# A change to a kernel

A Trainium2 kernel in raw Bass. Each change is traced through the code before it is run; then its result is given, and at the end why.

## The inputs

From the reference program:

~~~python
D_MODEL = 1024
BATCH = 1
SEQ = 1024
DEPTH = 2
DEC_BATCH = 8
DEC_SEQ = 8
PAST_LEN = 256
PAGE_SIZE = 128
N_A_LAYERS = DEPTH // 2
N_B_LAYERS = DEPTH - N_A_LAYERS
D_FF = 4 * D_MODEL
EPS = 1e-6
A_HEADS = 8
A_DK = D_MODEL // A_HEADS
A_DV = D_MODEL // A_HEADS
A_QK_W = A_HEADS * A_DK
A_V_W = A_HEADS * A_DV
A_CONV = 4
A_CHUNK = 64
A_CONV_W = 2 * A_QK_W + A_V_W
A_IN_W = A_CONV_W + A_V_W + 2 * A_HEADS
B_HEADS = 8
B_HD = D_MODEL // (2 * B_HEADS)
B_QK_W = B_HEADS * 2 * B_HD
B_V_W = B_HEADS * 2 * B_HD
ROPE_THETA = 500000.0
ROT_DIM = B_HD // 4
Q_BLOCK = 128
kernel_name = "yoco_gdn_diffattn_step"
~~~

The reference program's inputs, by name, type and shape:

~~~text
x_prompt: float32 [1, 1024, 1024]
x_sample: float32 [8, 8, 1024]
cache_k: float32 [20, 128, 8, 2, 64]
cache_v: float32 [20, 128, 8, 128]
page_table: int32 [8, 2]
state_delta: float32 [1, 8, 8, 128, 128]
state_conv: float32 [1, 8, 3, 3072]
ln_mix: float32 [2, 1024]
ln_mlp: float32 [2, 1024]
w_up: float32 [2, 1024, 4096]
w_down: float32 [2, 4096, 1024]
w_in_a: float32 [1, 1024, 4112]
conv_a: float32 [1, 4, 3072]
a_log: float32 [1, 8]
dt_bias: float32 [1, 8]
o_norm_a: float32 [1, 128]
w_out_a: float32 [1, 1024, 1024]
ln_kv: float32 [1024]
w_kv: float32 [1024, 2048]
k_norm: float32 [64]
w_q_b: float32 [1, 1024, 1024]
q_norm_b: float32 [1, 64]
lam_q1: float32 [1, 64]
lam_k1: float32 [1, 64]
lam_q2: float32 [1, 64]
lam_k2: float32 [1, 64]
subln_b: float32 [1, 128]
w_out_b: float32 [1, 1024, 1024]
~~~

## The kernel

This version passes the check below. Parts that the changes do not touch are left out, as marked.

~~~python
import math
import numpy as np
import concourse.bass as bass
from concourse import mybir
F32 = mybir.dt.float32
F32R = mybir.dt.float32r
BF16 = mybir.dt.bfloat16
I32 = mybir.dt.int32
ALU = mybir.AluOpType
ACT = mybir.ActivationFunctionType
AX = mybir.AxisListType
ds = bass.ds
P = 128
D = 1024
KC = D // P
SEQ = 1024
NB, NQ = 8, 8
NS = NB * NQ
T = SEQ + NS
GRP = 364
TP = 3 * GRP
WIDTH = [GRP, GRP, T - 2 * GRP]
H = 8
# ... lines 24 to 26 left out
TAPS = 4
CONVW = 3 * D
U = SEQ // P + 1
UW = U * P
NG = 3
GW = 3 * P
LV = 7
HB = P // 2
B_HD = 64
# ... lines 36 to 41 left out
NEG = -1e30
def causal_mask():
    j, i = np.arange(P)[:, None], np.arange(P)[None, :]
    prompt = (i >= j).astype(np.float32)
    sample = ((i >= j) & (i // NQ == j // NQ)).astype(np.float32)
    return np.stack([prompt, prompt, prompt, sample], 1)
def level_masks():
    j, i = (np.arange(P) % HB)[:, None], np.arange(HB)[None, :]
    out = []
    for l in range(LV - 1):
        b = 1 << l
        out.append(-((i // (2 * b) == j // (2 * b)) & (i % (2 * b) >= b) & (j % (2 * b) < b)).astype(np.float32))
    out.append((i == j).astype(np.float32))
    return np.stack(out, 1)
# ... lines 56 to 67 left out
        self.sem, self.per = nc.alloc_semaphore(name), per
    def at(self, i, k=None):
        v = i * self.per + (self.per if k is None else k)
        return max(v, 0) if isinstance(v, int) else v
class Slab:
    def __init__(self, n0, per=0, j=0):
        self.args = (n0, per, j)
        self.slot = n0 % 2
        self.n = n0 + per * j
        self.half = n0 // 2 + (per // 2) * j
# ... lines 78 to 80 left out
def program(nc, x_prompt, x_sample, cache_k, cache_v, page_table, state_delta, state_conv,
# ... lines 82 to 87 left out
    class Region:
        def __init__(self, at):
            self.at = at
        def tensor(self, name, shape, dt=F32):
            size = int(np.prod(shape[1:])) * (2 if dt == BF16 else 4)
            t = nc.alloc_sbuf_tensor_at(name, shape, dt, offset=base + self.at)
            self.at += (size + 31) // 32 * 32
            assert self.at <= top, (name, self.at, top)
            return t
    mem = Region(0)
# ... lines 98 to 101 left out
    RAW = [mem.tensor(f"w_raw{s}", [P, KC, P]) for s in range(2)]
# ... lines 103 to 105 left out
    IDENT = mem.tensor("ident", [P, P])
    ONES = mem.tensor("ones", [P, P])
    PAR = mem.tensor("params", [P, 44])
    cw_at = mem.at
    CW = mem.tensor("conv_w", [P, TAPS, 3, H])
    LAM = mem.tensor("lam", [P, 2])
# ... lines 112 to 115 left out
    PS = nc.alloc_psum_tensor("ps", [P, 8, 512], F32)
# ... lines 117 to 121 left out
    def load_slab(sp, s, src, wide=False):
        dst = RAW[s.slot][:, :, :]
        if wide:
            dst = dst.rearrange("p (k a) c -> p k (a c)", a=2)
        sp.wait_ge(w_lo.sem, w_lo.at(s.n - 2))
        sp.dma_start(dst, src).then_inc(w_dma[s.slot], 16)
# ... lines 128 to 134 left out
    def hi_slab(act, s):
        act.wait_ge(w_scaled.sem, w_scaled.at(s.n))
        act.wait_ge(w_used.sem, w_used.at(s.n - 2))
        nc.scalar.activation(WH[s.slot][:, :, :], RAW[s.slot][:, :, :], ACT.Copy).then_inc(w_hi.sem, 1)
    def lo_slab(dve, s):
        dve.wait_ge(w_hi.sem, w_hi.at(s.n))
        nc.vector.tensor_tensor(WL[s.slot][:, :, :], RAW[s.slot][:, :, :], WH[s.slot][:, :, :].bitcast(F32),
                                ALU.subtract).then_inc(w_lo.sem, 1)
    def slab_products(s, bank, xh, xl, ks, chunks, cols=None, first=True, last=True):
# ... lines 144 to 156 left out
    block_stack = block_cm.__enter__()
    mem = Region(work_at)
# ... lines 159 to 165 stand in the diff
    SSC = mem.tensor("sum_sq_token", [P, U])
    DIAG = [mem.tensor(f"diag{i}", [P, P]) for i in range(2)]
    SQ0 = mem.tensor("sq_token", [P, D])
    keep = Region(top - 12288)
    INC = keep.tensor("inc", [P, 4, P])
    LMASK = keep.tensor("level_masks", [P, LV, HB])
    BM = keep.tensor("batch_mask", [NS, NB])
    SCT = keep.tensor("state_conv_t", [P, 3, H, NB, TAPS - 1])
    HSA = keep.tensor("head_scalars_all", [P, H, 6, U])
    HS = keep.tensor("head_scalars", [P, 6, U])
    E8A = keep.tensor("sample_decay_all", [P, H, NB])
    E8 = keep.tensor("sample_decay", [P, NB])
    CWH = keep.tensor("conv_w_head", [P, TAPS, 3])
    TAIL = keep.tensor("conv_tail", [P, 3, 27])
    TAILT = keep.tensor("conv_tail_t", [27, 3, P])
    c_in = nc.alloc_semaphore("constants_in")
    r_in = nc.alloc_semaphore("rows_in")
    x_in = [nc.alloc_semaphore(f"x_in{i}") for i in range(4)]
    s_tr = Steps(nc, "start_transposed")
    s_cp = Steps(nc, "start_copied")
    t_tr = Steps(nc, "xy_transposed")
    t_hi = Steps(nc, "x_hi_and_y_copied_by_scalar")
    t_lo = Steps(nc, "x_lo_and_y_copied_by_vector")
    t_ss = Steps(nc, "x_sum_sq")
    t_dg = Steps(nc, "x_diag")
    t_bc = Steps(nc, "x_sum_bcast")
    l_dv = Steps(nc, "lam_vector")
# ... lines 193 to 236 stand in the diff
                mm = nc.tensor.transpose(PS[:, b + k // 4, (k % 4) * P:(k % 4) * P + w],
                                         XIN[t % 4][0:w, k * P:(k + 1) * P], IDENT[0:w, 0:w])
# ... lines 239 to 257 stand in the diff
        nc.tensor.matmul(PS[:, t // 4, (t % 4) * P:(t % 4) * P + w], ONES[0:w, :], DIAG[t % 2][0:w, 0:w],
                         start=True, stop=True).then_inc(t_bc.sem, 1)
    def exp_ln_set():
        nc.scalar.preload_act_table_set("natural_log_exp_and_others")
    def start_scalar(act):
# ... lines 263 to 269 stand in the diff
            nc.scalar.activation(SQ0[0:w, :], XIN[t % 4][0:w, :], ACT.Square,
                                 accum_out=SSC[0:w, t:t + 1]).then_inc(t_ss.sem, 1)
            act.wait_ge(t_tr.sem, t_tr.at(t))
            b = 4 + 2 * (t % 2)
            for half in range(2):
# ... lines 275 to 299 stand in the diff
            dve.wait_ge(t_bc.sem, t_bc.at(t - 2))
            nc.vector.tensor_scalar(DIAG[t % 2][0:w, 0:w], IDENT[0:w, 0:w], SSC[0:w, t:t + 1], None,
                                    ALU.mult).then_inc(t_dg.sem, 1)
            dve.wait_ge(t_hi.sem, t_hi.at(t))
            b = 4 + 2 * (t % 2)
            for half in range(2):
                c = (slice(None), slice(4 * half, 4 * half + 4), slice(t * P, t * P + w))
# ... lines 307 to 313 stand in the diff
        dve.wait_ge(l_ac.sem, l_ac.at(0))
        nc.vector.tensor_tensor(LSC[:, 6:7], LSC[:, 3:4], LSC[:, 2:3], ALU.subtract).then_inc(l_dv.sem, 1)
# ... lines 316 to 321 stand in the diff
    QKV = [mem.tensor(f"{n}_t", [P, UW]) for n in "qkv"]
    ZS = mem.tensor("z_silu", [P, TP])
    QD = mem.tensor("q_decayed", [P, UW])
    a_lt = mem.at
    LT = mem.tensor("lower_t", [P, U, HB])
    LX = mem.tensor("lower_cross_t", [HB, U, HB])
    a_at = mem.at
# ... lines 329 to 332 left out
    UI = mem.tensor("inverse_t", [P, U, P])
    a_y = mem.at
    YY = mem.tensor("half_product", [P, U, HB])
    mem.at = a_y + UW * 4
    ATT = mem.tensor("attn_t", [P, U, P])
    a_k = mem.at
    KB = mem.tensor("k_scaled", [P, U, P])
    KD = mem.tensor("k_decayed", [P, U, P])
# ... lines 341 to 346 left out
    assert mem.at <= top - 12288, (mem.at, top - 12288)
    SB8 = Region(a_lt).tensor("state_sample", [P, NB, P])
    SQ = Region(a_at).tensor("squares", [P, TP])
    WT = Region(a_t).tensor("w_t", [P, U, P])
    DT = Region(a_u).tensor("decay_t", [P, UW])
# ... lines 352 to 358 stand in the diff
    BAF = mem.tensor("ba_features", [P, TP])
    BA = mem.tensor("ba", [P, U, 16])
    GT = [mem.tensor(f"gate{i}", [P, H, U]) for i in range(4)]
    ADT = mem.tensor("a_log_dt", [P, 2, H])
# ... lines 363 to 427 stand in the diff
        act.wait_ge(g_act.sem, g_act.at(2))
        nc.scalar.activation(GT[2][:, :, :], GT[2][:, :, :], ACT.Exp, scale=-1.0).then_inc(g_act.sem, 1)
# ... lines 430 to 436 stand in the diff
        nc.scalar.activation(HSA[:, :, 5, :], PS[:, 6, 0:U * H].rearrange("p (u h) -> p h u", h=H),
# ... lines 438 to 463 stand in the diff
        dve.wait_ge(g_act.sem, g_act.at(5))
        step(nc.vector.tensor_scalar(GT[0][:, :, :], GT[0][:, :, :], 1.0, None, ALU.add))
        step(nc.vector.reciprocal(HSA[:, :, 1, :], GT[0][:, :, :]))
        step(nc.vector.scalar_tensor_tensor(GT[2][:, :, :], GT[1][:, :, :], 0.0, GT[2][:, :, :], ALU.max, ALU.add))
        step(nc.vector.tensor_tensor(GT[2][:, :, :], GT[2][:, :, :],
                                     ADT[:, 0, :].unsqueeze(2).to_broadcast([P, H, U]), ALU.mult))
        step(nc.vector.tensor_scalar(HSA[:, :, 0, :], GT[2][:, :, :], -1.0, None, ALU.mult))
        nc.vector.memset(HSA[NS:P, :, 0, U - 1:U], 0.0)
# ... lines 472 to 490 stand in the diff
    a_cv = Steps(nc, "conv_taps", TAPS)
# ... lines 492 to 543 left out
    def b3(bank, n=3):
# ... lines 545 to 553 left out
    TI, UC = TU[:, 0], TU[:, 1]
# ... lines 555 to 557 left out
    def load_in(sp, g, s):
        load_slab(sp, in_slab(g, s), w_in_a[0, :, ds(s * D + g * P, P)].rearrange("(k p) c -> p k c", p=P))
# ... lines 560 to 564 left out
    def next_head_loads(sp, g):
        if isinstance(g, int) and g == H - 1:
            proj_a.first_loads(sp)
        else:
# ... lines 569 to 575 stand in the diff
        tails_out(sp, 0)
    def delta_sync(sp, h, g):
        if g is not None:
            load_in(sp, g, 2)
# ... lines 580 to 583 left out
        if g is not None:
            load_in(sp, g, 3)
# ... lines 586 to 673 left out
    def delta_levels_tensor(pe, h):
        def half(r):
            L, G = r // 3 + 1, r % 3
# ... lines 677 to 695 left out
        def join(r):
            L, G = r // 3 + 1, r % 3
# ... lines 698 to 758 left out
    def scan_sample_u(pe, h):
        pe.wait_ge(d_uc.sem, d_uc.at(h, U - 1))
        pe.wait_ge(d_si, 16 * h + 16)
        last = U - 1
# ... lines 763 to 766 left out
        mm = nc.tensor.matmul(PS[:, 3, 0:NS], VB[:, last, :], UI[:, last, 0:NS], start=False, stop=True,
                              skip_group_check=True)
        mm.then_inc(d_pu.sem, 1)
    def scan_sample_o(pe, h):
        last = U - 1
        pe.wait_ge(d_uc.sem, d_uc.at(h, U))
        pe.wait_ge(d_oc.sem, d_oc.at(h, U - 1))
        nc.tensor.transpose(PS[:, 4, 0:P], U8T[:, :], IDENT[:, :]).then_inc(d_pu.sem, 1)
# ... lines 775 to 779 left out
        mm = nc.tensor.matmul(PS[:, 3, 0:NS], U8[:, :], ATT[0:NS, last, 0:NS], start=False, stop=True,
                              skip_group_check=True)
        mm.then_inc(d_po.sem, 1)
    def scan_sample_state(pe, h):
        last = U - 1
# ... lines 785 to 790 left out
    def first_products(pe, n):
        for b in range(3):
            pe.wait_ge(a_ev.sem, a_ev.at(n.n, b + 1) - 4)
            for t, (w, x) in enumerate(((WH, XH), (WH, XL), (WL, XH))):
                nc.tensor.matmul(PS[:, b, 0:GRP], w[n.slot][:, 0, :], x[:, 0, b * GRP:(b + 1) * GRP],
                                 start=t == 0, stop=False)
    def delta_first_window_tensor(pe):
        for s in range(4):
            n = in_slab(0, s)
            pe.wait_ge(w_lo.sem, w_lo.at(n.n))
# ... lines 801 to 806 stand in the diff
                    tail_tensor(pe, 0)
# ... lines 808 to 881 left out
    def delta_main_scalar(act, h, slab):
        act.wait_ge(d_pu.sem, d_pu.at(h, 0))
        for G in range(NG):
            act.wait_ge(d_df.sem, d_df.at(h, G + 1))
            for x in range(3):
                u = 3 * G + x
                ins = nc.scalar.activation(DB[:, cols(u)], DT[:, cols(u)], ACT.Exp, bias=HS[:, 0, u:u + 1])
# ... lines 889 to 895 left out
        for G in range(NG):
# ... lines 897 to 901 left out
            for x in range(3):
                u = 3 * G + x
                ins = nc.scalar.activation(KD[:, u, :], PS[:, G, cols(x)], ACT.Copy, scale=HS[:, 4, u:u + 1])
            ins.then_inc(d_vk.sem, 1)
        for r in range(NR):
            L, G = r // 3 + 1, r % 3
# ... lines 908 to 915 left out
            rows = slice(0, P) if L < LV - 1 else half_rows(1)
            nc.scalar.activation(gc(YY, G, n)[rows], PS[rows, G, 0:n * HB], ACT.Copy).then_inc(d_yc.sem, 1)
            if L == LV - 1:
                for v in range(2):
                    q = half_rows(v)
                    ins = nc.scalar.activation(g3(UI, G)[q, :, hcols(v)], UC[q, 3 * G:3 * G + 3, :], ACT.Copy)
                ins.then_inc(d_dc.sem, 1)
        for G in range(NG):
            act.wait_ge(d_pw.sem, d_pw.at(h, G + 1))
            act.wait_ge(d_py.sem, d_py.at(h))
            nc.scalar.activation(g3(WT, G), b3(G), ACT.Copy, scale=-1.0).then_inc(d_wc.sem, 1)
    def u_scalar(act, h, t):
# ... lines 928 to 932 left out
        nc.scalar.activation(UU[t % 2][:, :], PS[:, 3, 0:P], ACT.Copy, scale=HS[:, 1, t:t + 1]).then_inc(d_uc.sem, 1)
    def sample_u_t_scalar(act, h):
        act.wait_ge(d_pu.sem, d_pu.at(h, U))
        nc.scalar.activation(U8T[:, :], PS[:, 3, 0:P], ACT.Copy).then_inc(d_uc.sem, 1)
    def sample_u_scalar(act, h):
        act.wait_ge(d_pu.sem, d_pu.at(h))
        nc.scalar.activation(U8[:, :], PS[0:NS, 4, 0:P], ACT.Copy, scale=HS[0:NS, 1, U - 1:U]).then_inc(d_uc.sem, 1)
    def o_scalar(act, h, t):
# ... lines 941 to 943 left out
        w = tile_width(t)
# ... lines 945 to 951 stand in the diff
                exp_ln_set()
            elif s == 2:
                act.wait_ge(a_si.sem, a_si.at(0, 1))
                norm_square(act, q_sq, QKV[0][:, 0:TP])
# ... lines 956 to 1030 left out
    def delta_main_vector(dve, h, slab):
        dve.wait_ge(d_pu.sem, d_pu.at(h, 0))
        def differences(G):
            dve.wait_ge(d_pg.sem, d_pg.at(h, G + 1))
            for x in range(3):
                u = 3 * G + x
                ins = nc.vector.tensor_scalar(DT[:, cols(u)], PS[:, G, cols(x)], HS[:, 2, u:u + 1], 0.0,
# ... lines 1038 to 1065 left out
        for r in range(NR):
            L, G = r // 3 + 1, r % 3
# ... lines 1068 to 1112 left out
    def conv_tap(dve, h, g, s, w):
        i = 3 * g + s
        if w == 0:
            dve.wait_ge(a_ev.sem, a_ev.at(4 * g + s))
            if s == 0 and h is not None:
                dve.wait_ge(d_kk.sem, d_kk.at(h))
                dve.wait_ge(d_tk.sem, d_tk.at(h))
        else:
            dve.wait_ge(a_cv.sem, a_cv.at(i, w))
        for out, src in ((QKV[s][:, 0:SEQ], RP[s % 2][:, w:w + SEQ]),
                         (QKV[s][:, SEQ:T].rearrange("p (b q) -> p b q", b=NB), RS[s % 2][:, :, w:w + NQ])):
            if w == 0:
                ins = nc.vector.tensor_scalar(out, src, CWH[:, w, s:s + 1], None, ALU.mult)
            else:
                ins = nc.vector.scalar_tensor_tensor(out, src, CWH[:, w, s:s + 1], out, ALU.mult, ALU.add)
        ins.then_inc(a_cv.sem, 1)
    def evacuate(dve, g, s):
        n = in_slab(g, s).n
        if s == 3:
            dve.wait_ge(o_mu.sem, o_mu.at(g - 1, 1))
            dve.wait_ge(w_used.sem, w_used.at(n))
            for b in range(3):
                c = slice(b * GRP, (b + 1) * GRP)
                nc.vector.tensor_tensor(ZS[:, c], PS[:, b, 0:GRP], RSTD[:, c], ALU.mult).then_inc(a_ev.sem, 1 + b // 2)
            return
        p, q = RP[s % 2], RS[s % 2]
        o = TAPS - 1
        if s == 2:
            dve.wait_ge(a_cv.sem, a_cv.at(3 * g))
        else:
            dve.wait_ge(a_cv.sem, a_cv.at(3 * g - 1))
        nc.vector.tensor_copy(q[:, :, 0:o], SCT[:, s, ds(g, 1), :, :].rearrange("p a b w -> p (a b) w"))
        dve.wait_ge(w_used.sem, w_used.at(n))
        for b in range(2):
            nc.vector.tensor_tensor(p[:, o + b * GRP:o + (b + 1) * GRP], PS[:, b, 0:GRP], RSTD[:, b * GRP:(b + 1) * GRP],
                                    ALU.mult).then_inc(a_ev.sem, 1)
        r = SEQ - 2 * GRP
        nc.vector.tensor_tensor(p[:, o + 2 * GRP:o + SEQ], PS[:, 2, 0:r], RSTD[:, 2 * GRP:SEQ], ALU.mult)
        nc.vector.tensor_tensor(q[:, :, o:o + NQ], PS[:, 2, r:r + NS].rearrange("p (b q) -> p b q", b=NB),
                                RSTD[:, SEQ:T].rearrange("p (b q) -> p b q", b=NB), ALU.mult).then_inc(a_ev.sem, 1)
        dve.wait_ge(a_ev.sem, a_ev.at(n, 3))
        nc.vector.tensor_copy(TAIL[:, s, 0:o], p[:, SEQ:SEQ + o])
        nc.vector.tensor_copy(TAIL[:, s, o:o + NB * o].rearrange("p (b w) -> p b w", b=NB),
                              q[:, :, NQ:NQ + o]).then_inc(a_ev.sem, 1)
    def evacuate_q(dve, g, b):
# ... lines 1158 to 1160 left out
        bank = NEXT_BANK[b]
# ... lines 1162 to 1172 left out
        nc.vector.tensor_tensor(q[:, :, o:o + NQ], PS[:, bank, r:r + NS].rearrange("p (b q) -> p b q", b=NB),
                                RSTD[:, SEQ:T].rearrange("p (b q) -> p b q", b=NB), ALU.mult).then_inc(a_ev.sem, 1)
# ... lines 1175 to 1177 left out
        nc.vector.tensor_copy(TAIL[:, 0, o:o + NB * o].rearrange("p (b w) -> p b w", b=NB),
                              q[:, :, NQ:NQ + o]).then_inc(a_ev.sem, 1)
    def qk_normed(dve, g, s):
        dve.wait_ge(q_ln.sem, q_ln.at(2 * g + s))
        src = QKV[s][:, 0:TP]
        nc.vector.scalar_tensor_tensor(src, src, DH ** -0.5 if s == 0 else 1.0, RN[:, :], ALU.mult,
                                       ALU.mult).then_inc(q_mu.sem, 1)
    def conv_weights(dve, g):
        dve.wait_ge(a_cv.sem, a_cv.at(3 * g - 1))
        nc.vector.tensor_copy(CWH[:, :, :], CW[:, :, :, ds(g, 1)].rearrange("p w s a -> p w (s a)")).then_inc(a_cw.sem, 1)
        dve.wait_ge(a_cw.sem, a_cw.at(g))
    def head_scalars(dve, g):
        nc.vector.tensor_scalar(E8[:, :], E8A[:, ds(g, 1), :].rearrange("p a b -> p (a b)"), 1.0, None, ALU.mult)
# ... lines 1191 to 1205 stand in the diff
                head_scalars(dve, 0)
            evacuate(dve, 0, s)
        qk_normed(dve, 0, 1)
    def gate_o(dve, h, step):
        o = MIX[:, ds(h, 1), :].rearrange("p a c -> p (a c)")
        if step == 0:
# ... lines 1212 to 1253 left out
    def delta_main_gpsimd(pool, h):
        pool.wait_ge(d_pu.sem, d_pu.at(h, 0))
        for L in range(LV - 1):
            for G in range(NG):
# ... lines 1258 to 1269 left out
                if L == 3:
                    m = 0 if G < 2 else 1
                    nc.gpsimd.tensor_tensor(g3(ATT, G), g3(ATT, G), INC[:, m:m + 3, :], ALU.mult).then_inc(d_am.sem, 1)
                nc.gpsimd.tensor_tensor(AT[:, L % 3, 3 * G:3 * G + n, :], g3(LT, G, n),
                                        LMASK[:, L:L + 1, :].to_broadcast([P, n, HB]), ALU.mult).then_inc(d_at.sem, 1)
# ... lines 1275 to 1284 left out
    def delta_window_gpsimd(pool, h, g):
# ... lines 1286 to 1291 left out
        nc.gpsimd.tensor_tensor(UZ[:, :, :], U8[:, :].unsqueeze(1).to_broadcast([NS, NB, P]),
                                BM[:, :].unsqueeze(2).to_broadcast([NS, NB, P]), ALU.mult).then_inc(d_uz.sem, 1)
        pool.wait_ge(d_po.sem, d_po.at(h))
        pool.wait_ge(d_si, 16 * h + 16)
        nc.gpsimd.tensor_tensor(SB8[:, :, :], SB8[:, :, :], bc(E8[:, :]), ALU.mult).then_inc(d_uz.sem, 1)
    def over_delta_heads(eng, body):
# ... lines 1298 to 1304 stand in the diff
        over_delta_heads(sp, body)
# ... lines 1306 to 1311 stand in the diff
            delta_levels_tensor(pe, h)
            delta_window_tensor(pe, h, h + 1)
# ... lines 1314 to 1317 left out
    def delta_all_scalar(act):
        hi_slab(act, Slab(0))
# ... lines 1320 to 1324 left out
        over_delta_heads(act, body)
        delta_main_scalar(act, H - 1, None)
# ... lines 1327 to 1332 stand in the diff
            dve.wait_ge(q_mu.sem, q_mu.at(2 * h + 1))
            delta_main_vector(dve, h, in_slab(h + 1, 1))
            delta_window_vector(dve, h, h + 1)
        over_delta_heads(dve, body)
# ... lines 1337 to 1345 stand in the diff
            scale_slab(pool, in_slab(h + 1, 1), G_MIX0)
            delta_main_gpsimd(pool, h)
# ... lines 1348 to 1351 left out
    mem = Region(mix_at)
    OL = mem.tensor("mix_lo", [P, H, TP], F32R)
    mem = Region(mix_at)
    HID0 = [mem.tensor(f"hidden0_{n}", [P, 4, TP], F32R) for n in ("hi", "lo")]
    mem = Region(work_at)
# ... lines 1357 to 1362 left out
    mem = Region(work_at)
# ... lines 1364 to 1393 left out
        def tensor(self, pe):
            def body(j):
                for s in range(2):
                    n = self.slab(j, s)
                    pe.wait_ge(w_lo.sem, w_lo.at(n.n))
                    pe.wait_ge(self.free.sem, self.free.at(2 * j + s - 2))
                    for k in range(KC):
                        if j == 0 and s == 0:
                            pe.wait_ge(self.lo.sem, self.lo.at(k))
                        mm = slab_products(n, 3 * s, OH, OL, [k], KC)
                    mm.then_inc(w_used.sem, 1)
            for j in range(KC // 2):
                body(j)
# ... lines 1407 to 1513 left out
        def tensor(self, pe):
            def body(part, kind, g, par, s, n, o, op, u, up, d, after):
                first = part == "head" and s == 0
                pe.wait_ge(w_lo.sem, w_lo.at(n.n))
                if kind == "up":
                    pe.wait_ge(self.free.sem, self.free.at(o - 2))
                    for k in range(KC):
                        if first:
                            self.before.x_ready(pe, k)
                        mm = slab_products(n, 3 * op, XH, XL, [k], KC)
                    mm.then_inc(w_used.sem, 1)
                    if first:
                        pe.wait_ge(self.before.sums.sem, self.before.sums.at(KC - 1))
                        for c in range(3):
                            if c == 2:
                                pe.wait_ge(self.rs.sem, self.rs.at(0, 1))
                            nc.tensor.matmul(PS[:, 6 + c % 2, 0:WIDTH[c]], ONES[:, :], SQA[:, c * GRP:c * GRP + WIDTH[c]],
                                             start=True, stop=True).then_inc(self.ss.sem, 1)
                    return
                if s == 0:
                    pe.wait_ge(self.lo.sem, self.lo.at(4 * g + 3))
                for a in range(2):
                    pe.wait_ge(self.free.sem, self.free.at(o + a - 2))
                    mm = slab_products(n, 3 * ((op + a) % 2), HID[par][0], HID[par][1], range(4), 4,
                                       cols=slice(a * P, (a + 1) * P))
                    mm.then_inc(self.half.sem if a == 0 else w_used.sem, 1)
            self.run(pe, body)
# ... lines 1541 to 1627 left out
    mem = Region(work_at)
# ... lines 1629 to 1633 left out
    KS = [KS0, KS1]
# ... lines 1635 to 1642 left out
    PT = [mem.tensor(f"probs_t{i}", [P, SEQ // P, P]) for i in range(2)]
# ... lines 1644 to 1663 left out
    VR = MIX[:, H - 1, :]
# ... lines 1665 to 1711 left out
    def att_load(sp, j, a, s):
        src = w_q_b[0] if s == 1 else w_kv
# ... lines 1714 to 1726 left out
    def att_sync(sp):
# ... lines 1728 to 1733 left out
        for n, full in enumerate((np.eye(P), np.where(k > q, NEG, 0.0))):
            for part in range(2):
                rows = full[part * B_HD:(part + 1) * B_HD]
# ... lines 1737 to 1739 left out
        for dst, a, name in ((COS[:, :], tables[:, 0], "c_cos"), (SIN[:, :], tables[:, 1], "c_sin"),
                             (BO64[:, :], np.kron(np.eye(2), np.ones((B_HD, B_HD))), "c_map_ones"),
                             (STK[:, :], np.concatenate([np.eye(NS)] * 2), "c_stack"),
                             (MASKF[:, :], mask, "c_masks")):
# ... lines 1744 to 1748 left out
        def key_pages(h, before=None):
            head = ds(h, 1)
            for n in range(NB * NPG):
                src = cache_k[pages[n], :, head, :, :].rearrange("a t b m d -> (a t b) (m d)")
# ... lines 1753 to 1768 left out
        def body(j, a):
            h = 2 * j + a
            last = is_head(j, a, H - 1)
# ... lines 1772 to 1774 left out
            for n in range(NB * NPG):
                src = cache_v[pages[n], :, head, :].rearrange("a t b d -> (a t b) d")
# ... lines 1777 to 1879 left out
        mm = nc.tensor.matmul(PS[:, 6, SUMS:SUMS + w], ONES[:, :], SQO[p % 2][:, 0:w], start=True, stop=i == NT)
# ... lines 1881 to 2307 left out
        for step in range(3):
# ... lines 2309 to 2312 left out
        for step in range(3):
# ... lines 2314 to 2538 left out
~~~

## The check

Each version is built for the chip and then run in the instruction-level simulator with its race detector on. The run must end, and the outputs must be finite and agree with the reference within bounds. A version can fail by a data race, a semaphore race, a deadlock, NaN or inf, wrong values, a read of memory that it has not written, or a refusal by the build. The simulator fills memory that was never written with NaN and refuses most reads of bytes that still belong to an earlier tile.

## Change 1, to the kernel above

~~~diff
--- before.py
+++ after.py
@@ -159,7 +159,7 @@
     XIN = [mem.tensor(f"x_in{i}", [P, D]) for i in range(4)]
     PROWS = mem.tensor("param_rows", [44, P])
     CROWS = mem.tensor("conv_rows", [TAPS * 3 * H, P])
-    SROWS = mem.tensor("state_conv_rows", [NB * (TAPS - 1), CONVW])
+    SROWS = mem.tensor("state_conv_rows", [4 * NB * (TAPS - 1), CONVW // 4])
     LROW = mem.tensor("lam_row", [1, 2, 2, B_HD])
     LPROD = mem.tensor("lam_prod", [1, 2, B_HD])
     LSC = mem.tensor("lam_scalars", [1, 8])
@@ -193,44 +193,63 @@
     l_ac = Steps(nc, "lam_scalar")
     n_ln = Steps(nc, "rstd_steps")
     pads = Steps(nc, "pads_set")
-    N_CONST, N_ROWS = 5, 17
+    N_CONST, N_ROWS = 16, 9
     def tile_width(t):
         return P if t < SEQ // P else NS
+    def x_rows_in(sp, t):
+        if t >= 4:
+            sp.wait_ge(t_tr.sem, t_tr.at(t - 4))
+            sp.wait_ge(t_ss.sem, t_ss.at(t - 4))
+        w = tile_width(t)
+        src = x_prompt[0, t * P:(t + 1) * P, :] if t < U - 1 else x_sample.rearrange("b q d -> (b q) d")
+        sp.dma_start(XIN[t % 4][0:w, :], src).then_inc(x_in[t % 4], 16)
+    def x_in_at(t):
+        return 16 * (t // 4 + 1) + (16 if t % 4 == 0 else 0)
     def start_sync(sp):
-        def const(dst, a, name):
-            sp.dma_start(dst, nc.inline_tensor(np.ascontiguousarray(a), name).ap()).then_inc(c_in, 16)
-        const(IDENT[:, :], np.eye(P, dtype=np.float32), "c_ident")
-        xs = x_sample.rearrange("b q d -> (b q) d")
-        for t in range(U):
-            if t == 4:
-                const(ONES[:, :], np.ones((P, P), np.float32), "c_ones")
-                rows = [(0, ln_mix[0]), (8, ln_mix[1]), (16, ln_mlp[0]), (24, ln_mlp[1]), (32, ln_kv)]
-                for r, v in rows:
-                    sp.dma_start(PROWS[r:r + KC, :], v.rearrange("(k c) -> k c", c=P)).then_inc(r_in, 16)
-                sp.dma_start(PROWS[40:41, :], o_norm_a).then_inc(r_in, 16)
-                sp.dma_start(PROWS[41:42, :], subln_b).then_inc(r_in, 16)
-                for m in range(2):
-                    c = slice(m * B_HD, (m + 1) * B_HD)
-                    sp.dma_start(PROWS[42:43, c], k_norm.rearrange("(a c) -> a c", a=1)).then_inc(r_in, 16)
-                    sp.dma_start(PROWS[43:44, c], q_norm_b).then_inc(r_in, 16)
-                sp.dma_start(CROWS[:, :], conv_a[0].rearrange("w (r c) -> (w r) c", c=P)).then_inc(r_in, 16)
-                sp.dma_start(SROWS[:, :], state_conv[0].rearrange("b w c -> (b w) c")).then_inc(r_in, 16)
-                for n, v in enumerate((lam_q1, lam_k1, lam_q2, lam_k2)):
-                    sp.dma_start(LROW[:, n // 2, n % 2, :], v).then_inc(r_in, 16)
-                const(INC[:, :, :], causal_mask(), "c_inc")
-                const(LMASK[:, :, :], level_masks(), "c_levels")
-                const(BM[:, :], np.repeat(np.eye(NB, dtype=np.float32), NQ, 0), "c_batch")
-            if t >= 4:
-                sp.wait_ge(t_tr.sem, t_tr.at(t - 4))
-                sp.wait_ge(t_ss.sem, t_ss.at(t - 4))
-            w = tile_width(t)
-            src = x_prompt[0, t * P:(t + 1) * P, :] if t < U - 1 else xs
-            sp.dma_start(XIN[t % 4][0:w, :], src).then_inc(x_in[t % 4], 16)
+        def inline(dst, a, name):
+            return sp.dma_start(dst, nc.inline_tensor(np.ascontiguousarray(a.astype(np.float32)), name).ap())
+        inline(IDENT[:, :], np.eye(P), "c_ident").then_inc(x_in[0], 16)
+        x_rows_in(sp, 0)
+        x_rows_in(sp, 1)
+        for r, v in ((0, ln_mix), (16, ln_mlp)):
+            sp.dma_start(PROWS[r:r + 16, :], v.rearrange("l (k c) -> (l k) c", c=P)).then_inc(r_in, 16)
+        sp.dma_start(PROWS[32:40, :], ln_kv.rearrange("(k c) -> k c", c=P)).then_inc(r_in, 16)
+        sp.dma_start(PROWS[40:41, :], o_norm_a).then_inc(r_in, 16)
+        sp.dma_start(PROWS[41:42, :], subln_b).then_inc(r_in, 16)
+        for m in range(2):
+            c = slice(m * B_HD, (m + 1) * B_HD)
+            sp.dma_start(PROWS[42:43, c], k_norm.rearrange("(a c) -> a c", a=1)).then_inc(r_in, 16)
+            sp.dma_start(PROWS[43:44, c], q_norm_b).then_inc(r_in, 16)
+        x_rows_in(sp, 2)
+        x_rows_in(sp, 3)
+        end = 4 * D + 2 * H
+        sp.dma_start(WBR[:, :, :], w_in_a[0, :, end - P:end].rearrange("(k p) c -> p k c", p=P)).then_inc(gp, 16)
+        x_rows_in(sp, 4)
+        load_in(sp, 0, 0)
+        x_rows_in(sp, 5)
+        sp.dma_start(CROWS[:, :], conv_a[0].rearrange("w (r c) -> (w r) c", c=P)).then_inc(c_in, 16)
+        for q in range(4):
+            c = slice(q * CONVW // 4, (q + 1) * CONVW // 4)
+            sp.dma_start(SROWS[q * 24:(q + 1) * 24, :], state_conv[0].rearrange("b w c -> (b w) c")[:, c]).then_inc(c_in, 16)
+        sp.dma_start(ADT[:, 0, :], a_log[0, :].partition_broadcast(P)).then_inc(c_in, 16)
+        sp.dma_start(ADT[:, 1, :], dt_bias[0, :].partition_broadcast(P)).then_inc(c_in, 16)
+        x_rows_in(sp, 6)
+        for n, v in enumerate((lam_q1, lam_k1, lam_q2, lam_k2)):
+            sp.dma_start(LROW[:, n // 2, n % 2, :], v).then_inc(c_in, 16)
+        x_rows_in(sp, 7)
+        x_rows_in(sp, 8)
+        load_in(sp, 0, 1)
+        inline(INC[:, :, :], causal_mask(), "c_inc").then_inc(c_in, 16)
+        inline(LMASK[:, :, :], level_masks(), "c_levels").then_inc(c_in, 16)
+        inline(BM[:, :], np.repeat(np.eye(NB), NQ, 0), "c_batch").then_inc(c_in, 16)
+        inline(BO8[:, :], np.kron(np.eye(P // NQ), np.ones((NQ, NQ))), "c_batch_ones").then_inc(c_in, 16)
+        bm = np.zeros((P, NB))
+        bm[:NS] = np.repeat(np.eye(NB), NQ, 0)
+        inline(BMF[:, :], bm, "c_batch_mask").then_inc(c_in, 16)
     def start_tensor(pe):
-        pe.wait_ge(c_in, 16 * N_CONST)
         for t in range(U):
             w = tile_width(t)
-            pe.wait_ge(x_in[t % 4], 16 * (t // 4 + 1))
+            pe.wait_ge(x_in[t % 4], x_in_at(t))
             pe.wait_ge(t_lo.sem, t_lo.at(t - 2))
             b = 4 + 2 * (t % 2)
             for k in range(KC):
@@ -239,19 +258,20 @@
             mm.then_inc(t_tr.sem, 1)
             if t >= 1:
                 sum_bcast(pe, t - 1)
+            if t == 3:
+                pe.wait_ge(r_in, 16 * N_ROWS)
+                nc.tensor.transpose(PS[:, 3, 0:44], PROWS[:, :], IDENT[0:44, 0:44]).then_inc(s_tr.sem, 1)
         sum_bcast(pe, U - 1)
-        pe.wait_ge(r_in, 16 * N_ROWS)
-        nc.tensor.transpose(PS[:, 3, 0:44], PROWS[:, :], IDENT[0:44, 0:44]).then_inc(s_tr.sem, 1)
+    def start_rows_tensor(pe):
+        pe.wait_ge(c_in, 16 * N_CONST)
         pe.wait_ge(s_cp.sem, s_cp.at(0))
-        nc.tensor.transpose(PS[:, 3, 0:96], CROWS[:, :], IDENT[0:96, 0:96]).then_inc(s_tr.sem, 1)
+        nc.tensor.transpose(PS[:, 3, 0:96], CROWS[:, :], IDENT[0:96, 0:96])
+        for c in range(6):
+            dst = PS[:, 3, (c + 1) * 96:(c + 2) * 96] if c < 2 else PS[:, 7, (c - 2) * 96:(c - 1) * 96]
+            mm = nc.tensor.transpose(dst, SROWS[:, c * P:(c + 1) * P], IDENT[0:96, 0:96])
+        mm.then_inc(s_tr.sem, 1)
         pe.wait_ge(l_dv.sem, l_dv.at(4))
-        pe.wait_ge(s_cp.sem, s_cp.at(1))
-        nc.tensor.matmul(PS[:, 3, 0:2], ONES[0:1, :], LSC[:, 4:6], start=True, stop=True).then_inc(s_tr.sem, 1)
-        pe.wait_ge(t_lo.sem, t_lo.at(U - 1))
-        for r in range(24):
-            mm = nc.tensor.transpose(PS[:, 4 + r // 12, (r % 12) * 24:(r % 12) * 24 + 24],
-                                     SROWS[:, r * P:(r + 1) * P], IDENT[0:24, 0:24])
-        mm.then_inc(s_tr.sem, 1)
+        nc.tensor.matmul(PS[:, 7, 384:386], ONES[0:1, :], LSC[:, 4:6], start=True, stop=True).then_inc(s_tr.sem, 1)
     def sum_bcast(pe, t):
         pe.wait_ge(t_dg.sem, t_dg.at(t))
         w = tile_width(t)
@@ -263,7 +283,7 @@
         exp_ln_set()
         for t in range(U):
             w = tile_width(t)
-            act.wait_ge(x_in[t % 4], 16 * (t // 4 + 1))
+            act.wait_ge(x_in[t % 4], x_in_at(t))
             if t == 0:
                 act.wait_ge(pads.sem, pads.at(0))
             act.wait_ge(t_ss.sem, t_ss.at(t - 1))
@@ -275,25 +295,33 @@
                 ins = nc.scalar.activation(XH[:, 4 * half:4 * half + 4, t * P:t * P + w],
                                            PS[:, b + half, :].rearrange("p (k c) -> p k c", k=4)[:, :, 0:w], ACT.Copy)
             ins.then_inc(t_hi.sem, 1)
-        act.wait_ge(s_tr.sem, s_tr.at(0))
-        nc.scalar.activation(PAR[:, :], PS[:, 3, 0:44], ACT.Copy).then_inc(s_cp.sem, 1)
-        act.wait_ge(s_tr.sem, s_tr.at(1))
-        nc.scalar.activation(CW[:, :, :, :].rearrange("p a b c -> p (a b c)"), PS[:, 3, 0:96], ACT.Copy).then_inc(s_cp.sem, 1)
+            if t == 3:
+                act.wait_ge(s_tr.sem, s_tr.at(0))
+                nc.scalar.activation(PAR[:, :], PS[:, 3, 0:44], ACT.Copy).then_inc(s_cp.sem, 1)
+            elif t == 6:
+                act.wait_ge(g_pool.sem, g_pool.at(0))
+                nc.scalar.activation(WBH[:, :, :], WBR[:, :, :], ACT.Copy).then_inc(g_act.sem, 1)
+    def start_rows_scalar(act):
         act.wait_ge(l_dv.sem, l_dv.at(1))
         nc.scalar.activation(LSC[:, 2:4], LSC[:, 0:2], ACT.Exp).then_inc(l_ac.sem, 1)
+        hi_slab(act, Slab(1))
+        act.wait_ge(s_tr.sem, s_tr.at(1))
+        nc.scalar.activation(CW[:, :, :, :].rearrange("p a b c -> p (a b c)"), PS[:, 3, 0:96], ACT.Copy)
+        tails = SCT[:, :, :, :, :].rearrange("p s h b w -> p (s h) (b w)").rearrange("p (q c) r -> p c q r", q=4)
+        for c in range(6):
+            rows = PS[:, 3, (c + 1) * 96:(c + 2) * 96] if c < 2 else PS[:, 7, (c - 2) * 96:(c - 1) * 96]
+            ins = nc.scalar.activation(tails[:, c], rows.rearrange("p (q r) -> p q r", q=4), ACT.Copy)
+        ins.then_inc(s_cp.sem, 1)
         act.wait_ge(s_tr.sem, s_tr.at(2))
-        nc.scalar.activation(LAM[:, :], PS[:, 3, 0:2], ACT.Copy).then_inc(s_cp.sem, 1)
-        act.wait_ge(s_tr.sem, s_tr.at(3))
-        nc.scalar.activation(SCT[:, :, :, :, :].rearrange("p s h b w -> p (s h b w)").rearrange("p (k c) -> p k c", k=2),
-                             PS[:, 4:6, 0:288], ACT.Copy).then_inc(s_cp.sem, 1)
+        nc.scalar.activation(LAM[:, :], PS[:, 7, 384:386], ACT.Copy).then_inc(s_cp.sem, 1)
     def start_vector(dve):
         nc.vector.memset(XH[:, :, T:TP].bitcast(F32), 0.0)
         nc.vector.memset(XL[:, :, T:TP].bitcast(F32), 0.0)
         nc.vector.memset(MIX[:, :, T:TP], 0.0)
         nc.vector.memset(RSTD[:, T:TP], 0.0)
         nc.vector.memset(PS[:, 2:4, WIDTH[2]:GRP], 0.0)
+        nc.vector.memset(ONES[:, :], 1.0)
         nc.vector.memset(SSC[:, :], 0.0).then_inc(pads.sem, 1)
-        dve.wait_ge(c_in, 16 * N_CONST)
         for t in range(U):
             w = tile_width(t)
             dve.wait_ge(t_ss.sem, t_ss.at(t))
@@ -307,7 +335,10 @@
                 ins = nc.vector.tensor_tensor(XL[c], PS[:, b + half, :].rearrange("p (k c) -> p k c", k=4)[:, :, 0:w],
                                               XH[c].bitcast(F32), ALU.subtract)
             ins.then_inc(t_lo.sem, 1)
-        dve.wait_ge(r_in, 16 * N_ROWS)
+            if t == 6:
+                gates_split_vector(dve)
+    def start_rows_vector(dve):
+        dve.wait_ge(c_in, 16 * N_CONST)
         nc.vector.tensor_tensor(LPROD[:, :, :], LROW[:, :, 0, :], LROW[:, :, 1, :], ALU.mult).then_inc(l_dv.sem, 1)
         dve.wait_ge(l_dv.sem, l_dv.at(0))
         nc.vector.tensor_reduce(LSC[:, 0:2], LPROD[:, :, :], AX.X, ALU.add).then_inc(l_dv.sem, 1)
@@ -316,6 +347,7 @@
         dve.wait_ge(l_dv.sem, l_dv.at(2))
         for c, sign in ((4, 1.0), (5, -1.0)):
             nc.vector.tensor_scalar(LSC[:, c:c + 1], LSC[:, 6:7], -LAM_INIT, sign, ALU.add, ALU.mult).then_inc(l_dv.sem, 1)
+        lo_slab(dve, Slab(1))
     mem = Region(work_at)
     RP = [mem.tensor(f"conv_in_prompt{i}", [P, TAPS - 1 + SEQ]) for i in range(2)]
     RS = [mem.tensor(f"conv_in_sample{i}", [P, NB, TAPS - 1 + NQ]) for i in range(2)]
@@ -352,7 +384,7 @@
     DB = Region(a_y).tensor("decay_beta_t", [P, UW])
     UZ = Region(a_y).tensor("u_by_batch", [NS, NB, P])
     RN = Region(a_k).tensor("head_rstd", [P, TP])
-    mem = Region(a_lt)
+    mem = Region(a_at + 4384)
     WBR = mem.tensor("w_ba_raw", [P, KC, P])
     WBH = mem.tensor("w_ba_hi", [P, KC, P], F32R)
     WBL = mem.tensor("w_ba_lo", [P, KC, P], F32R)
@@ -363,65 +395,55 @@
     GZ = mem.tensor("g_by_batch", [P, H, NB])
     BO8 = mem.tensor("batch_ones", [P, P])
     BMF = mem.tensor("batch_mask_full", [P, NB])
+    assert mem.at <= a_k
     gp = nc.alloc_semaphore("gate_in")
     g_pool = Steps(nc, "gate_pool")
     g_pe = Steps(nc, "gate_pe")
     g_act = Steps(nc, "gate_scalar")
     g_dve = Steps(nc, "gate_vector")
     g_bf = Steps(nc, "gate_features")
-    def gates_sync(sp):
-        sp.wait_ge(t_dg.sem, t_dg.at(U - 1))
-        sp.wait_ge(s_cp.sem, s_cp.at(3))
-        end = 4 * D + 2 * H
-        sp.dma_start(WBR[:, :, :], w_in_a[0, :, end - P:end].rearrange("(k p) c -> p k c", p=P)).then_inc(gp, 16)
-        sp.dma_start(ADT[:, 0, :], a_log[0, :].partition_broadcast(P)).then_inc(gp, 16)
-        sp.dma_start(ADT[:, 1, :], dt_bias[0, :].partition_broadcast(P)).then_inc(gp, 16)
-        bo = np.kron(np.eye(P // NQ), np.ones((NQ, NQ))).astype(np.float32)
-        sp.dma_start(BO8[:, :], nc.inline_tensor(bo, "c_batch_ones").ap()).then_inc(gp, 16)
-        bm = np.zeros((P, NB), np.float32)
-        bm[:NS] = np.repeat(np.eye(NB, dtype=np.float32), NQ, 0)
-        sp.dma_start(BMF[:, :], nc.inline_tensor(bm, "c_batch_mask").ap()).then_inc(gp, 16)
     def gates_gpsimd(pool):
         pool.wait_ge(s_cp.sem, s_cp.at(0))
-        pool.wait_ge(gp, 80)
+        pool.wait_ge(gp, 16)
         nc.gpsimd.tensor_tensor(WBR[:, :, :], WBR[:, :, :],
                                 gain(G_MIX0).unsqueeze(2).to_broadcast([P, KC, P]), ALU.mult).then_inc(g_pool.sem, 1)
     def gates_tensor(pe):
         pe.wait_ge(g_dve.sem, g_dve.at(0))
         pe.wait_ge(t_lo.sem, t_lo.at(U - 1))
-        pe.wait_ge(s_cp.sem, s_cp.at(3))
         for k in range(KC):
             for t, (w, x) in enumerate(((WBH, XH), (WBH, XL), (WBL, XH))):
                 for g in range(3):
                     mm = nc.tensor.matmul(PS[:, 4 + g, 0:WIDTH[g]], w[:, k, :], x[:, k, g * GRP:g * GRP + WIDTH[g]],
                                           start=(k == 0 and t == 0), stop=(k == KC - 1 and t == 2))
         mm.then_inc(g_pe.sem, 1)
+    def gates_to_token_tensor(pe):
         pe.wait_ge(g_bf.sem, g_bf.at(0))
-        pe.wait_ge(n_ln.sem, n_ln.at(1))
         for u in range(U):
             w = tile_width(u)
-            mm = nc.tensor.transpose(PS[0:w, u // 3, (u % 3) * P:(u % 3 + 1) * P], BAF[:, u * P:u * P + w],
+            mm = nc.tensor.transpose(PS[0:w, 4 + u // 3, (u % 3) * P:(u % 3 + 1) * P], BAF[:, u * P:u * P + w],
                                      IDENT[:, :])
         mm.then_inc(g_pe.sem, 1)
+    def gates_sums_tensor(pe):
         pe.wait_ge(g_dve.sem, g_dve.at(10))
-        for u in range(U):
-            nc.tensor.matmul(PS[:, 5, u * H:(u + 1) * H], INC[:, 0 if u < U - 1 else 3, :], HSA[:, :, 0, u],
-                             start=True, stop=True)
-        for u in range(U):
-            nc.tensor.matmul(PS[:, 6, u * H:(u + 1) * H], ONES[:, :] if u < U - 1 else BO8[:, :], HSA[:, :, 0, u],
-                             start=True, stop=True)
+        prompt = HSA[:, :, 0, 0:U - 1].rearrange("p h u -> p u h")
+        sample = HSA[:, :, 0, U - 1]
+        last = slice((U - 1) * H, U * H)
+        nc.tensor.matmul(PS[:, 5, 0:(U - 1) * H], INC[:, 0, :], prompt, start=True, stop=True)
+        nc.tensor.matmul(PS[:, 5, last], INC[:, 3, :], sample, start=True, stop=True)
+        nc.tensor.matmul(PS[:, 6, 0:(U - 1) * H], ONES[:, :], prompt, start=True, stop=True)
+        nc.tensor.matmul(PS[:, 6, last], BO8[:, :], sample, start=True, stop=True)
         pe.wait_ge(g_dve.sem, g_dve.at(11))
+        pe.wait_ge(s_cp.sem, s_cp.at(2))
         nc.tensor.matmul(PS[:, 7, 0:H * NB], ONES[:, :], GZ[:, :, :].rearrange("p h b -> p (h b)"),
                          start=True, stop=True).then_inc(g_pe.sem, 1)
     def gates_scalar(act):
-        act.wait_ge(g_pool.sem, g_pool.at(0))
-        nc.scalar.activation(WBH[:, :, :], WBR[:, :, :], ACT.Copy).then_inc(g_act.sem, 1)
         act.wait_ge(t_bc.sem, t_bc.at(U - 1))
         nc.scalar.activation(RSTD[:, 0:SEQ].rearrange("p (a c) -> p a c", a=2), PS[:, 0:2, :], ACT.Ln,
                              scale=1.0 / D, bias=EPS).then_inc(n_ln.sem, 1)
         nc.scalar.activation(RSTD[:, SEQ:T], PS[:, 2, 0:NS], ACT.Ln, scale=1.0 / D, bias=EPS).then_inc(n_ln.sem, 1)
         act.wait_ge(n_ln.sem, n_ln.at(1))
         nc.scalar.activation(RSTD[:, 0:T], RSTD[:, 0:T], ACT.Exp, scale=-0.5).then_inc(n_ln.sem, 1)
+        start_rows_scalar(act)
         act.wait_ge(g_dve.sem, g_dve.at(4))
         nc.scalar.activation(GT[0][:, :, :], GT[0][:, :, :], ACT.Exp, scale=-1.0).then_inc(g_act.sem, 1)
         nc.scalar.activation(GT[2][:, :, :], GT[1][:, :, :], ACT.Abs).then_inc(g_act.sem, 1)
@@ -430,7 +452,7 @@
         act.wait_ge(g_act.sem, g_act.at(3))
         nc.scalar.activation(GT[2][:, :, :], GT[2][:, :, :], ACT.Ln, bias=1.0).then_inc(g_act.sem, 1)
         nc.scalar.activation(ADT[:, 0, :], ADT[:, 0, :], ACT.Exp).then_inc(g_act.sem, 1)
-        act.wait_ge(g_dve.sem, g_dve.at(13))
+        act.wait_ge(g_dve.sem, g_dve.at(14))
         nc.scalar.activation(HSA[:, :, 0, :], GT[0][:, :, :], ACT.Ln).then_inc(g_act.sem, 1)
         nc.scalar.activation(HSA[:, :, 3, :], HSA[:, :, 2, :], ACT.Exp).then_inc(g_act.sem, 1)
         nc.scalar.activation(HSA[:, :, 4, :], GT[3][:, :, :], ACT.Exp).then_inc(g_act.sem, 1)
@@ -438,26 +460,27 @@
                              ACT.Exp).then_inc(g_act.sem, 1)
         nc.scalar.activation(E8A[:, :, :], PS[:, 7, 0:H * NB].rearrange("p (h b) -> p h b", b=NB),
                              ACT.Exp).then_inc(g_act.sem, 1)
+    def gate_step(dve, i, ins):
+        ins.then_inc(g_dve.sem, 1)
+        dve.wait_ge(g_dve.sem, g_dve.at(i))
+    def gates_split_vector(dve):
+        dve.wait_ge(g_act.sem, g_act.at(0))
+        gate_step(dve, 0, nc.vector.tensor_tensor(WBL[:, :, :], WBR[:, :, :], WBH[:, :, :].bitcast(F32), ALU.subtract))
+        gate_step(dve, 1, nc.vector.memset(BA[:, :, :], 0.0))
     def gates_vector(dve):
-        n = [0]
+        n = [2]
         def step(ins):
-            ins.then_inc(g_dve.sem, 1)
+            gate_step(dve, n[0], ins)
             n[0] += 1
-            dve.wait_ge(g_dve.sem, g_dve.at(n[0] - 1))
-        dve.wait_ge(s_cp.sem, s_cp.at(3))
-        dve.wait_ge(g_act.sem, g_act.at(0))
-        step(nc.vector.tensor_tensor(WBL[:, :, :], WBR[:, :, :], WBH[:, :, :].bitcast(F32), ALU.subtract))
-        step(nc.vector.memset(BA[:, :, :], 0.0))
         dve.wait_ge(n_ln.sem, n_ln.at(2))
         dve.wait_ge(g_pe.sem, g_pe.at(0))
-        dve.wait_ge(gp, 80)
         nc.vector.tensor_tensor(grouped(BAF[:, :]), banks(4), grouped(RSTD[:, :]), ALU.mult).then_inc(g_bf.sem, 1)
         dve.wait_ge(g_pe.sem, g_pe.at(1))
         for g in range(3):
             m = 3 if g < 2 else 2
             nc.vector.tensor_copy(BA[:, 3 * g:3 * g + m, :],
-                                  PS[:, g, 0:m * P].rearrange("p (u c) -> p u c", u=m)[:, :, P - 2 * H:P])
-        step(nc.vector.tensor_copy(BA[0:NS, U - 1, :], PS[0:NS, 2, 3 * P - 2 * H:3 * P]))
+                                  PS[:, 4 + g, 0:m * P].rearrange("p (u c) -> p u c", u=m)[:, :, P - 2 * H:P])
+        step(nc.vector.tensor_copy(BA[0:NS, U - 1, :], PS[0:NS, 6, 3 * P - 2 * H:3 * P]))
         step(nc.vector.tensor_copy(GT[0][:, :, :], BA[:, :, 0:H].rearrange("p u h -> p h u")))
         step(nc.vector.tensor_tensor(GT[1][:, :, :], BA[:, :, H:2 * H].rearrange("p u h -> p h u"),
                                      ADT[:, 1, :].unsqueeze(2).to_broadcast([P, H, U]), ALU.add))
@@ -472,19 +495,25 @@
         step(nc.vector.memset(HSA[NS:P, :, 1, U - 1:U], 0.0))
         step(nc.vector.tensor_tensor(GZ[:, :, :], HSA[:, :, 0, U - 1:U].to_broadcast([P, H, NB]),
                                      BMF[:, :].unsqueeze(1).to_broadcast([P, H, NB]), ALU.mult))
+        for i in range(2):
+            nc.vector.memset(RP[i][:, 0:TAPS - 1], 0.0)
+        for i in range(3):
+            nc.vector.memset(QKV[i][:, T:UW], 0.0)
+        step(nc.vector.memset(QD[:, T:UW], 0.0))
+        assert n[0] == 13, n[0]
+    def gates_sums_vector(dve):
+        n = [13]
+        def step(ins):
+            gate_step(dve, n[0], ins)
+            n[0] += 1
         dve.wait_ge(g_pe.sem, g_pe.at(2))
         step(nc.vector.tensor_copy(HSA[:, :, 2, :], PS[:, 5, 0:U * H].rearrange("p (u h) -> p h u", h=H)))
         step(nc.vector.tensor_tensor(GT[3][:, :, :], PS[:, 6, 0:U * H].rearrange("p (u h) -> p h u", h=H),
                                      HSA[:, :, 2, :], ALU.subtract))
         dve.wait_ge(g_act.sem, g_act.at(10))
         step(nc.vector.tensor_scalar(HSA[:, :, 0, :], HSA[:, :, 0, :], -1.0, None, ALU.mult))
-        nc.vector.memset(HSA[NS:P, :, 0, U - 1:U], NEG)
-        for i in range(2):
-            nc.vector.memset(RP[i][:, 0:TAPS - 1], 0.0)
-        for i in range(3):
-            nc.vector.memset(QKV[i][:, T:UW], 0.0)
-        step(nc.vector.memset(QD[:, T:UW], 0.0))
-        assert n[0] == 16, n[0]
+        step(nc.vector.memset(HSA[NS:P, :, 0, U - 1:U], NEG))
+        assert n[0] == 17, n[0]
     a_ev = Steps(nc, "conv_in_ready", 4)
     a_un = Steps(nc, "next_q_unit_products", 2)
     a_cw = Steps(nc, "conv_w_ready")
@@ -569,7 +598,7 @@
             load_in(sp, g + 1, 0)
             load_in(sp, g + 1, 1)
     def delta_first_sync(sp):
-        for s in range(4):
+        for s in range(2, 4):
             load_in(sp, 0, s)
         next_head_loads(sp, 0)
         sp.wait_ge(a_tc.sem, a_tc.at(0))
@@ -801,6 +830,10 @@
             if s == 0:
                 pe.wait_ge(n_ln.sem, n_ln.at(1))
             for k in range(KC):
+                if s == 0 and k == 3:
+                    gates_to_token_tensor(pe)
+                if s == 1 and k == 1:
+                    gates_sums_tensor(pe)
                 if s == 2 and 2 <= k < 5:
                     pe_norm(pe, q_pe, q_sq, q_ln, 0, k - 2)
                 if s == 3 and k == 4:
@@ -945,7 +978,7 @@
         nc.scalar.activation(OR[:, t * P:t * P + w],
                              PS[:, 4 if t < U - 1 else 3, 0:w], ACT.Copy).then_inc(d_oc.sem, 1)
     def delta_first_window_scalar(act):
-        for s in range(4):
+        for s in range(1, 4):
             hi_slab(act, Slab(s + 1))
             if s == 1:
                 silu(act, 0, 0)
@@ -1191,15 +1224,16 @@
         nc.vector.tensor_scalar(HS[:, :, :], HSA[:, ds(g, 1), :, :].rearrange("p a s u -> p (a s) u"), 1.0,
                                 None, ALU.mult).then_inc(d_hs.sem, 1)
     def delta_first_window_vector(dve):
+        dve.wait_ge(s_cp.sem, s_cp.at(1))
         conv_weights(dve, 0)
-        for s in range(4):
-            if s > 0:
-                conv_tap(dve, None, 0, s - 1, 0)
-                conv_tap(dve, None, 0, s - 1, 1)
+        evacuate(dve, 0, 0)
+        gates_sums_vector(dve)
+        for s in range(1, 4):
+            conv_tap(dve, None, 0, s - 1, 0)
+            conv_tap(dve, None, 0, s - 1, 1)
             lo_slab(dve, Slab(s + 1))
-            if s > 0:
-                conv_tap(dve, None, 0, s - 1, 2)
-                conv_tap(dve, None, 0, s - 1, 3)
+            conv_tap(dve, None, 0, s - 1, 2)
+            conv_tap(dve, None, 0, s - 1, 3)
             if s == 2:
                 qk_normed(dve, 0, 0)
             if s == 3:
@@ -1298,7 +1332,6 @@
         for h in range(H - 1):
             body(h)
     def delta_all_sync(sp):
-        gates_sync(sp)
         delta_first_sync(sp)
         def body(h):
             delta_sync(sp, h, h + 1)
@@ -1306,6 +1339,7 @@
         delta_sync(sp, H - 1, None)
     def delta_all_tensor(pe):
         gates_tensor(pe)
+        start_rows_tensor(pe)
         delta_first_window_tensor(pe)
         def body(h):
             delta_pre_tensor(pe, h)
@@ -1327,6 +1361,7 @@
         delta_window_scalar(act, H - 1, None)
     def delta_all_vector(dve):
         lo_slab(dve, Slab(0))
+        start_rows_vector(dve)
         gates_vector(dve)
         delta_first_window_vector(dve)
         def body(h):
@@ -1337,9 +1372,8 @@
         delta_main_vector(dve, H - 1, None)
         delta_window_vector(dve, H - 1, None)
     def delta_all_gpsimd(pool):
-        pool.wait_ge(s_cp.sem, s_cp.at(0))
+        gates_gpsimd(pool)
         scale_slab(pool, Slab(0), G_MIX0)
-        gates_gpsimd(pool)
         for s in range(4):
             scale_slab(pool, Slab(s + 1), G_MIX0)
         def body(h):
~~~

### Trace

1. Hunks in order.
- SROWS becomes [96, 768].
- `N_CONST, N_ROWS` become 16 and 9. `start_sync` is reordered: IDENT on `x_in[0]`, WBR on `gp`, slabs 0 and 1 loaded early.
- PE: PROWS is transposed into bank 3 at t == 3. `start_rows_tensor` puts CROWS and SROWS in banks 3 and 7 and lambda in bank 7.
- ACT: PAR at t == 3, WBH at t == 6; `start_rows_scalar` holds the rest and `hi_slab(Slab(1))`.
- DVE: ONES by memset, `gates_split_vector` at t == 6, `start_rows_vector` with `lo_slab(Slab(1))`.
- The gate buffers move to `a_at + 4384`, with an assert against `a_k`. `gates_sync` goes.
- Gate transposes move from banks 0-2 to 4-6 inside the first window; the sums (banks 5, 6, 7) move to s == 1.
- Step numbers 13 to 17 shift. First-window loops start at 1 (SP at 2). The Pool order changes.

2. DMA counts. `c_in`: CROWS 1, SROWS 4, ADT 2, LROW 4, INC/LMASK/BM/BO8/BMF 5, total 16. `r_in`: 2 + 1 + 1 + 1 + 4 = 9. `gp`: one DMA, wait 16. `x_in[0]`: IDENT and x0 give 32, x4 gives 48, x8 gives 64. `x_in_at(0)` = 32, `(4)` = 48, `(8)` = 64; `(3)` = 16, `(7)` = 32. The Trainium skill's DMA page warns that a partial sum on a shared semaphore proves nothing. Here every wait takes the full total outstanding, and x4 is issued only after `t_tr.at(0)` and `t_ss.at(0)`, both past the wait for 32. That closes.

3. IDENT and ONES. PE waits 32 before its first transpose. DVE reads IDENT after `t_ss.at(0)`, which ACT raises after its own wait for 32. ONES is written by DVE before SSC; PE first reads it after `t_dg.at(0)`, a later DVE instruction, and the DVE queue is strict FIFO. Closed.

4. SROWS mapping. Row q*24 + r holds (b w) = r for channels q*768 onward. Transpose c gives [128, 96] with column q*24 + r, for channel block 6q + c. `tails` splits the 24 (s h) blocks as (q c), q=4, so `tails[:, c]` is [P, 4, 24] at block 6q + c. First c=0: blocks 0, 6, 12, 18; last c=5: 5, 11, 17, 23. Bank 3 takes columns 0:288, below the zeroed 360:364; bank 7 takes 0:384 and then 384:386. Values are right.

5. Space. After `a_at`, SQ takes 4368, padded to 4384. Gate buffers: 3*4096 + 4384 + 576 + 1152 + 64 + 256 + 512 + 32 = 19264, ending at `a_at` + 23648. Up to `a_k`, UI, the YY slot and ATT give 13824, and the omitted lines hold at least the tensors at `a_at` and `a_t`. AT by its use is three [U, HB] planes, 6912; TU two, 4608: 25344 in all, 1696 above. The AT and TU declarations are left out, so this total is inferred.

6. Does the early gate area touch live start data? Start buffers sum to 16384 + 512 + 512 + 3072 + 1024 + 512 + 32 + 64 + 1024 + 4096 = 27232 from `work_at`. RP/RS 8960, QKV 13824, ZS 4384, QD 4608, LT and LX 4608 put `a_at` at 36384. WBR starts at 40768, so they are disjoint.

7. Do gate memsets destroy rows still to be transposed? QKV[1] pad is 17920..18176, inside SROWS (17408..20480). DVE memsets it after `g_pe.at(1)`, raised in the first window, after `start_rows_tensor` on PE. QKV[2] pad lies in DIAG, last read earlier still. RP covers XIN; PE and ACT are done with XIN by the same chain and `t_ss`. Closed.

8. Start-phase cycles. ACT at t == 6 waits `g_pool.at(0)`; Pool needs `s_cp.at(0)` (ACT at t == 3) and WBR, issued before any waiting x load. PE at t == 3 waits `r_in`, issued before x2. DVE at t == 6 waits `g_act.at(0)`, which ACT reaches after `t_hi.at(6)`. SP for x8 needs t = 4 only. `load_slab` for n = 0 and 1 waits at 0. No cycle.

9. After start. ACT hi(0), Ln/Exp of RSTD, waits `l_dv.at(1)`; DVE lo(0), `c_in`, product, reduce. ACT Exp gives `l_ac`; DVE reaches `l_dv` 5, then waits `w_hi.at(1)`; ACT hi(1) needs Pool's scaling of Slab(1), next on Pool. PE gates, transposes, `l_dv.at(4)`, lambda. ACT copies, giving `s_cp` 3. DVE waits `g_pe.at(0)`, gives `g_bf`; PE runs s=0 k=0..2, then the gate transposes, giving `g_pe` 2. Closed.

10. Gate steps. 0, 1 in the split; 2, 3, 4 copies and add; ACT waits 4. After `g_act.at(5)`: 5..9, then 10 (HSA 1 memset), 11 (GZ), 12 (QD): 13, as asserted. Then 13, 14, with ACT waiting 14, then 15, 16: 17. `g_act` gets 0 in start and 1..10 in `gates_scalar`, and DVE waits 10.

11. Would PE at s == 1 deadlock with DVE? PE needs lo(1), done earlier, and free banks 0-2; `evacuate(dve, 0, 0)` precedes `gates_sums_vector`. Its sums need `g_dve.at(11)` and `s_cp.at(2)`, both earlier. DVE's wait for `g_act.at(10)` follows ACT's `g_dve.at(14)`. ACT then does hi(2), which DVE's lo(2) needs. No cycle.

12. Banks in the window. Slab products use 0-2, after `n_ln.at(1)`. Gate transposes write 4-6 after `g_bf`, when DVE has read them; sums write 5 and 6 after step 2 read the transposes, and bank 7 after `s_cp.at(2)`. ACT's last reads of 6 and 7 precede its squares at s == 2, hence `pe_norm`.

13. Matmul operand `prompt` is [P, 8, 8] with u stride 1 and h stride 54; output is 64 columns in u*8 + h order, matching the readers. It steps only inside a partition. The Trainium skill does not say whether a builder wants equal ranks; element counts agree.

14. Lambda in bank 7. PE raises `s_tr` 2 on the last transpose, then, after `l_dv.at(4)`, writes `PS[:, 7, 384:386]`. ACT after `s_tr.at(1)` reads bank 3, then bank 7 columns 0:384. Is the matmul ordered before those reads? No semaphore does so. Bytes are disjoint, but the Trainium skill's PSUM page warns that one bank and quadrant collides even at different columns. In time: ACT runs hi(1), 1024 elements per partition, after its Exp, while DVE needs three tiny operations to reach `l_dv` 5; ACT then makes three bank 3 copies before bank 7. The matmul has two columns, so it normally ends well before. A detector demanding an ordered edge per bank would object; one testing bytes or actual overlap would not.

15. Removed waits. `s_cp.at(3)` disappears from PE, DVE and SP; SCT and CW readers now have `dve.wait_ge(s_cp.sem, s_cp.at(1))`. The old `gates_sync` waits guarded an area that no longer overlaps start data.

16. Weighing: counts, aliases and engine cycles close. The riskiest new access is the lambda write beside ACT's bank 7 reads, held apart by bytes and by timing, with `s_cp.at(2)` guarding the next use of that bank. The 3-D moving operand and the inferred assert come after it. The forecast is a pass, with a bank conflict as the main alternative.

Verdict before the run: it passes the check (chance of passing: 70 in 100).

### Result

The version failed with a data race.

~~~text
PsumBankConflict: PSUM bank conflict (core 0): Activation READ(ps) and the earlier PE WRITE(ps) both use PSUM bank 7, partitions 0-31, and nothing orders them: the earlier instruction is PE instruction #162 and engine Activation is only synchronized with PE instructions through #161.
Prior Instruction I-2005 :  PE Matmult wait:S[lam_vector]>=5 out=[dt.float32@ps_set+3968:[[4096, 128], [1, 2]]] in=[dt.float32@lam_scalars_74_set+4:[[8, 1], [1, 2]], dt.float32@ones_60_set:[[128, 1], [1, 128]]] start_tensor_calc=True stop_tensor_calc=True tile_size=(32, 128) tile_position=(0, 0)  update:S[start_transposed]++1
Current Instruction I-24735 : ACT Activation out=[dt.float32@state_conv_t_82_set+48:[[576, 128], [144, 4], [1, 24]]] in=[dt.float32@ps_set+3584:[[4096, 128], [1, 96]], 0, 1, 0] func=ActivationFunctionType.Copy 
~~~

## Trying a fix

Step 14 found this fault. PE #162 is the lambda matmul at 3968, which is bank 7 column 384. The Activation read at 3584 is the `tails` copy for c=2. Activation knows PE only through #161, so its wait for `s_tr.at(2)` must precede that copy.

~~~diff
--- before.py
+++ after.py
@@ -308,4 +308,5 @@
         act.wait_ge(s_tr.sem, s_tr.at(1))
         nc.scalar.activation(CW[:, :, :, :].rearrange("p a b c -> p (a b c)"), PS[:, 3, 0:96], ACT.Copy)
+        act.wait_ge(s_tr.sem, s_tr.at(2))
         tails = SCT[:, :, :, :, :].rearrange("p s h b w -> p (s h) (b w)").rearrange("p (q c) r -> p c q r", q=4)
         for c in range(6):
@@ -313,5 +314,4 @@
             ins = nc.scalar.activation(tails[:, c], rows.rearrange("p (q r) -> p q r", q=4), ACT.Copy)
         ins.then_inc(s_cp.sem, 1)
-        act.wait_ge(s_tr.sem, s_tr.at(2))
         nc.scalar.activation(LAM[:, :], PS[:, 7, 384:386], ACT.Copy).then_inc(s_cp.sem, 1)
     def start_vector(dve):
~~~

Every Activation read of bank 7 here now follows the lambda matmul. That matmul needs `l_dv.at(4)`, which rests on the `Exp` issued earlier and on DVE, not on the copies, so no cycle arises. Semaphore counts and space stay as they were, and `s_cp.at(2)` still guards the later gate sums. The remaining risk is a second fault behind the first, in the moved gate buffers, the three-dimensional `prompt` operand or lines left out. Chance of passing: 82 in 100.

The patched version passed the check.

The run confirms that Activation's wait for `s_tr.at(2)` orders the pair, and that no second fault stops the check; the patched version was not run on a chip. The patch cures the fault. It also makes the bank 3 copies, `c` = 0 and 1, wait for the lambda matmul, which the fault does not ask for. "must precede that copy" is too strong: holding the lambda matmul until the copies out of bank 7 are done, or giving its result a bank that no other engine may be using at that time, would also remove the conflict. Bank 3 without a wait would not do, since `tails` copies read it as well.

## Why change 1 failed

The rule that decides the case is the Trainium skill's PSUM page: guard by bank × quadrant, since disjoint columns still collide. Before the change, lambda's matmul went to bank 3 behind `s_cp.at(1)`, after ACT had copied the CROWS result out, and the SROWS transposes went to banks 4 and 5. ACT's copy of those waited for the last increment of all, `s_tr.at(3)`.

On a chip nothing orders the pair either; an actual overlap raises `PSUM_COLLISION` and can return wrong data. Whether the timing would make them overlap was not run, but the missing order is a real hazard.

The trace in hindsight. Step 14 found the exact pair, said "No semaphore does so", cited the bank warning, then let an estimate of time excuse it: "it normally ends well before". The engines are unsynchronised, so the finding was already the verdict. Step 16 then called the pair "held apart by bytes and by timing", neither of which is an order. The removed line `pe.wait_ge(s_cp.sem, s_cp.at(1))`, which stood before the lambda matmul, showed what was lost.

Step 12 passed over the same place. It set bank 7's next use behind `s_cp.at(2)`, which is right, but looked only at that later use and not at the lambda write itself.

To carry over. When a change packs results with separate increments into one PSUM bank, check that every access to that bank and quadrant by another engine is ordered against each PE write there, before it or after it, whatever the columns. An estimate of timing closes nothing.
